# A change to a kernel

A Trainium2 kernel in Tile. Each change is traced through the code before it is run; then its result is given, and at the end why.

## The inputs

From the reference program:

~~~python
D_MODEL = 1024
BATCH = 1
SEQ = 1024
DEPTH = 1
ATT_HEADS = 8
ATT_KV_HEADS = 2
ATT_HEAD_DIM = 64
ATT_GROUP = ATT_HEADS // ATT_KV_HEADS
ATT_Q_DIM = ATT_HEADS * ATT_HEAD_DIM
ATT_KV_DIM = ATT_KV_HEADS * ATT_HEAD_DIM
WINDOW = 128
ATT_BLOCK = 128
ROPE_DIM = ATT_HEAD_DIM // 4
ROPE_THETA = 500000.0
GLA_HEADS = 4
GLA_KEY_DIM = D_MODEL // 2
GLA_VAL_DIM = D_MODEL
GLA_DK = GLA_KEY_DIM // GLA_HEADS
GLA_DV = GLA_VAL_DIM // GLA_HEADS
GLA_GATE_RANK = 16
GLA_GATE_NORM = 16.0
GLA_CHUNK = 64
N_EXPERTS = 16
EXPERT_FF = D_MODEL
CAPACITY_FACTOR = 2
PLE_DIM = 256
EPS = 1e-6
IN_SIZES = (ATT_Q_DIM, ATT_KV_DIM, ATT_KV_DIM,
            GLA_KEY_DIM, GLA_KEY_DIM, GLA_VAL_DIM, GLA_VAL_DIM,
            GLA_GATE_RANK, GLA_GATE_RANK, D_MODEL, D_MODEL)
IN_DIM = ATT_Q_DIM + 2 * ATT_KV_DIM + 2 * GLA_KEY_DIM + 2 * GLA_VAL_DIM + 2 * GLA_GATE_RANK + 2 * D_MODEL
kernel_name = "hybrid_swa_gla_ecmoe_block"
_drawn_inputs = setup_inputs
def setup_inputs(seed: int = 0) -> dict:
    key = jax.random.key(seed)
    ks = jax.random.split(key, 32)
    f32 = jnp.float32
    L, D = DEPTH, D_MODEL
    def w(k, shape, fan_in):
        return jax.random.normal(k, shape, f32) * (fan_in ** -0.5)
    def gain(k, shape):
        return 1.0 + 0.1 * jax.random.normal(k, shape, f32)
    x = jax.random.normal(ks[0], (BATCH, SEQ, D), f32)
    p = jax.random.normal(ks[1], (L, BATCH, SEQ, PLE_DIM), f32)
    offsets = jax.random.randint(ks[2], (BATCH, 1), 0, 1024, dtype=jnp.int32)
    positions = jnp.arange(SEQ, dtype=jnp.int32)[None, :] + offsets
    return {
        "x": x,
        "p": p,
        "positions": positions,
        "norm_mix": gain(ks[3], (L, D)),
        "w_in": w(ks[4], (L, D, IN_DIM), D),
        "gla_gate_up_fwd": w(ks[5], (L, GLA_GATE_RANK, GLA_KEY_DIM), GLA_GATE_RANK),
        "gla_gate_bias_fwd": 1.0 + 0.5 * jax.random.normal(ks[6], (L, GLA_KEY_DIM), f32),
        "gla_gate_up_bwd": w(ks[7], (L, GLA_GATE_RANK, GLA_KEY_DIM), GLA_GATE_RANK),
        "gla_gate_bias_bwd": 1.0 + 0.5 * jax.random.normal(ks[8], (L, GLA_KEY_DIM), f32),
        "attn_sink": 0.5 * jax.random.normal(ks[9], (L, ATT_HEADS), f32),
        "gla_norm": gain(ks[10], (L, GLA_VAL_DIM)),
        "w_branch_attn": w(ks[11], (L, ATT_Q_DIM, D), ATT_Q_DIM),
        "w_branch_gla": w(ks[12], (L, GLA_VAL_DIM, D), GLA_VAL_DIM),
        "w_out": w(ks[13], (L, D, D), D),
        "norm_ffn": gain(ks[14], (L, D)),
        "w_router": w(ks[15], (L, D, N_EXPERTS), D),
        "w_exp_gate": w(ks[16], (L, N_EXPERTS, D, EXPERT_FF), D),
        "w_exp_up": w(ks[17], (L, N_EXPERTS, D, EXPERT_FF), D),
        "w_exp_down": w(ks[18], (L, N_EXPERTS, EXPERT_FF, D), EXPERT_FF),
        "norm_ple": gain(ks[19], (L, D)),
        "w_ple_gate": w(ks[20], (L, D, D), D),
        "w_ple": w(ks[21], (L, PLE_DIM, D), PLE_DIM),
        "norm_final": gain(ks[22], (D,)),
    }
def setup_inputs(seed=0):
    import zlib
    import numpy as np
    out = dict(_drawn_inputs(seed))
    spreads = {}
    factors = {'attn_sink': 8.0, 'norm_ple': 3.221}
    for name, (base, spread) in spreads.items():
        noise = np.random.default_rng([zlib.crc32(name.encode()), seed]).standard_normal(out[name].shape)
        drawn = base * np.exp(spread * noise) if base else spread * noise
        out[name] = __import__('jax').numpy.asarray(drawn.astype(out[name].dtype))
    for name, factor in factors.items():
        out[name] = (out[name] * factor).astype(out[name].dtype)
    return out
~~~

## The kernel

This version passes the check below. Parts that the changes do not touch are left out, as marked.

~~~python
import math
from contextlib import ExitStack, contextmanager
from functools import partial
import concourse.bass as bass
import concourse.tile as tile
from concourse import mybir
from concourse._compat import with_exitstack
F32 = mybir.dt.float32
F32R = mybir.dt.float32r
BF16 = mybir.dt.bfloat16
I32 = mybir.dt.int32
U8 = mybir.dt.uint8
# ... lines 13 to 16 left out
X = mybir.AxisListType.X
T = 1024
NT = 8
D = 1024
KC = 8
EPS = 1e-6
NE = 16
# ... lines 24 to 30 left out
    def tile(self, shape, dt, behind=0, **kw):
        n = math.prod(shape[1:])
        if self.behind:
            at = behind // SIZE[dt]
            t = self.pool.tile([shape[0], n + self.behind // SIZE[dt]], dt, **kw)[:, at:at + n]
            return self.shaped(t, shape)
        per = 128 // SIZE[dt]
        if n % per == 0:
            return self.pool.tile(shape, dt, **kw)
        return self.shaped(self.pool.tile([shape[0], -(-n // per) * per], dt, **kw)[:, 0:n], shape)
# ... lines 41 to 56 left out
):
# ... lines 58 to 61 left out
    norm_ffn, w_router, w_eg, w_eu, w_ed = norm_ffn[0], w_router[0], w_eg[0], w_eu[0], w_ed[0]
    norm_ple, w_pg, w_ple = norm_ple[0], w_pg[0], w_ple[0]
    out = out[0]
    def pool(name, bufs=1, side=None, space=None, behind=0):
# ... lines 66 to 74 left out
    ctx.enter_context(tc.tile_pool(name="edge", bufs=1, side="right")).tile([128, 24], F32, name="edge")
    const = ctx.enter_context(pool("const"))
    small = ctx.enter_context(pool("small", bufs=3))
    ctx.enter_context(tc.tile_pool(name="edge_small", bufs=1)).tile([128, EDGE_SMALL], F32, name="edge_small")
    dram = ctx.enter_context(pool("dram", space=DRAM))
    ps = ctx.enter_context(pool("ps", bufs=2, space=PSUM))
    wraw = ctx.enter_context(pool("wraw", bufs=2))
    BUFS = {"mm": 2, "tr": 2, "a": 2, "b": 2}
    def bank(tag="mm"):
        return ps.tile([128, 512], F32, tag=tag, name="ps_" + tag, bufs=BUFS[tag])
    def bcast_row(ap1d, n):
        return bass.AP(tensor=ap1d.tensor, offset=ap1d.offset, ap=[[0, 128], [1, n]])
    in_order, behind = [False], [None]
    def on_pe(ins):
        if in_order[0]:
            if behind[0] is not None:
                tc.add_manual_dep(ins.ins, behind[0].name,
# ... lines 92 to 95 left out
    def matmul(*args, **kw):
        return on_pe(nc.tensor.matmul(*args, **kw))
    def turn(*args):
        return on_pe(nc.tensor.transpose(*args))
    def split(hi, lo, src, eng=nc.vector):
        return nc.scalar.copy(hi, src), eng.tensor_sub(lo, src, hi)
    def mm3(out_ps, sh, sl, mh, ml, start, stop):
        matmul(out_ps, sh, mh, start=start, stop=False)
        matmul(out_ps, sh, ml, start=False, stop=False)
        matmul(out_ps, sl, mh, start=False, stop=stop)
    def rstd_of(ssum, n, n_col=1, sp=None, eng=nc.vector):
        sp = sp or small
        shape = [128, n_col]
# ... lines 109 to 112 left out
        eng.tensor_scalar(t.bitcast(I32), v.bitcast(I32), 1, None, op0=ALU.logical_shift_right)
# ... lines 114 to 126 left out
    ident = const.tile([128, 128], F32, name="ident")
    nc.gpsimd.memset(ident, 1.0)
    nc.gpsimd.affine_select(ident, ident, pattern=[[1, 128]], compare_op=ALU.is_equal,
                            fill=0.0, base=0, channel_multiplier=-1)
# ... lines 131 to 139 left out
    gnorm, nfcol, plcol, posc = cols[:, 0:8], cols[:, 16:24], cols[:, 24:32], cols[:, 32:40]
# ... lines 141 to 152 left out
        pt = bank("a")
# ... lines 154 to 166 left out
    tok = const.tile([128, NT, 2], BF16, name="tok")
# ... lines 168 to 171 left out
    whl = ctx.enter_context(pool("whl", bufs=4, behind=256))
    def piece(loads, kc=KC, n=256, hl=None, cuts=1, eng=nc.vector, behind=0):
        raw = wraw.tile([128, kc, n], F32, tag="raw", name="raw")
        h, l = [(hl or whl).tile([128, kc, n], F32R, tag=x if hl else "hi", name=x, behind=behind)
                for x in ("wh", "wl")]
        for i in range(cuts):
            ks = slice(i * kc // cuts, (i + 1) * kc // cuts)
            for c0, ap in loads:
                nc.sync.dma_start(raw[:, ks, c0:c0 + ap.shape[1]], ap.rearrange("(c p) n -> p c n", p=128)[:, ks])
        for i in range(cuts):
            ks = slice(i * kc // cuts, (i + 1) * kc // cuts)
# ... lines 183 to 189 left out
    def proj_T(ps_ap, w, half, c0, src=None, nk=KC):
# ... lines 191 to 257 left out
        pt = bank("a")
# ... lines 259 to 275 left out
    with pool("wqp", behind=256) as wqp, pool("pro", bufs=2) as pro, pool("pro1") as pro1:
        nmix = gp.tile([128, D], F32, tag="sgr", name="nmix", bufs=2)
        ss = pro1.tile([128, NT], F32, name="ssx")
        xts = []
        def load_x(t):
            xt = pro.tile([128, D], F32, name="xt", bufs=4)
# ... lines 282 to 356 left out
    def z_proj():
        with pool("zw") as zw:
# ... lines 359 to 397 left out
            nc.vector.scalar_tensor_tensor(U[96:128], U[96:128].bitcast(F32), him[96:128], ul[96:128],
                                           op0=ALU.mult, op1=ALU.add)
    gate_proj(0, 0, new_sg)
    z_proj()
    with pool("lp") as lp:
        one = lp.tile([128, 128], F32, name="one")
        nc.gpsimd.memset(one, 1.0)
        for h in range(4):
# ... lines 406 to 409 left out
            for u in (3, 2, 1, 0):
                pp = bank("a")
# ... lines 412 to 419 left out
            for u in (3, 2, 1, 0):
                nc.vector.tensor_sub(lt[:, u], lm[:, u], lt[:, u])
                for c in range(4):
# ... lines 423 to 426 left out
                    nc.vector.tensor_tensor_scan(a, one, b, 0.0, op0=ALU.mult, op1=ALU.add)
# ... lines 428 to 436 left out
    def q_tile(t):
        pt = bank("tr")
        for c in range(4):
            turn(pt[:, c * 128:(c + 1) * 128], qts[t][:, c * 128:(c + 1) * 128], ident)
        qhl = ap2.tile([128, 2, 4, 128], F32R, name="qT")
        pt = pt.rearrange("p (c t) -> p c t", c=4)
# ... lines 443 to 448 left out
    def attn_block(b):
# ... lines 450 to 456 left out
        ks = slice(lo_b * 128, (hi_b + 1) * 128)
        n = nk * 128
        sinks = [v.rearrange("p (g c) -> p g c", g=2) for v in (sinkb, nsink)]
        for cp in range(2):
            cs = slice(2 * cp, 2 * cp + 2)
            sm = [[ap2.tile([128, 384], F32, name="sm", bufs=6) for _ in range(2)] for _ in range(2)]
            nmx = small.tile([128, 2, 2], F32, name="nmx")
            den = small.tile([128, 2, 2], F32, name="den")
            for c in range(2):
                hc = 2 * cp + c
                pss = [bank("a") for _ in range(2)]
                for g in range(2):
                    matmul(pss[g][:, 0:n], qhl[:, g, hc], kT_h[:, g, ks], start=True, stop=False)
                for g in range(2):
                    r = slice(g * 64, g * 64 + 64)
                    matmul(pss[g][:, 0:n], qhl[r, g, hc], kT_l[r, ks], start=False, stop=False)
# ... lines 473 to 477 left out
                for g in range(2):
                    nm = nmx[:, g, c:c + 1]
                    nc.vector.tensor_reduce(nm, pss[g][:, 0:n], axis=X, op=ALU.max, negate=True)
                    nc.vector.tensor_scalar(nm, nm, 0.125, sinks[1][:, g, hc:hc + 1], op0=ALU.mult, op1=ALU.min)
                    nc.scalar.activation(sm[g][c][:, 0:n], pss[g][:, 0:n], AF.Exp, bias=nm, scale=0.125,
# ... lines 483 to 489 left out
            for g in range(2):
                for c in range(2):
                    nc.vector.tensor_scalar(sm[g][c][:, 0:n], sm[g][c][:, 0:n], rd[:, g, c:c + 1],
                                            None, op0=ALU.mult)
            po = bank("b")[:, 0:256]
            for j in range(nk):
                pt = bank("tr")
                for g in range(2):
                    for c in range(2):
                        o = (g * 2 + c) * 128
                        turn(pt[:, o:o + 128], sm[g][c][:, j * 128:(j + 1) * 128], ident)
                pT = ap2.tile([128, 512], F32, name="PT", bufs=3)
                nc.scalar.copy(pT, pt)
                for g in range(2):
                    r = slice(g * 64, g * 64 + 64)
                    matmul(po[r], va[:, lo_b + j, r], pT[:, g * 256:g * 256 + 256],
                                     start=j == 0, stop=j == nk - 1)
            qs = slice((b % 4) * 128, (b % 4) * 128 + 128)
            split(ah[:, cs, qs], al[:, cs, qs], po.rearrange("p (c t) -> p c t", c=2))
    def m1_half(half, q):
        wba_v = w_ba.rearrange("(g c d) n -> g d c n", g=2, d=64)
        hs = slice(half * 512, half * 512 + 512)
        raw = wraw.tile([128, 4, 512], F32, tag="raw", name="raw")
        for g in range(2):
            nc.sync.dma_start(raw[g * 64:(g + 1) * 64], wba_v[g][:, :, q * 512:(q + 1) * 512])
        wh, wl = [whl.tile([128, 4, 512], F32R, tag="hi", name=x) for x in ("wh", "wl")]
        split(wh, wl, raw)
        for c2 in range(2):
            sg = gp.tile([128, 2, 512], F32, tag="sgr", name="sgr", bufs=2)
            rows = slice(q * 512 + c2 * 256, q * 512 + c2 * 256 + 256)
            nc.sync.dma_start(sg, sg_d[0, rows, hs].rearrange("(c p) t -> p c t", p=128))
            for c in range(2):
                pm = bank("mm")
                proj_T(pm, (wh, wl), 0, (c2 * 2 + c) * 128, src=atT[half], nk=4)
                nc.vector.scalar_tensor_tensor(sg[:, c], sg[:, c], 1.0, pm, op0=ALU.add, op1=ALU.mult)
            nc.gpsimd.dma_start(m1_d[rows, hs].rearrange("(c p) t -> p c t", p=128), sg)
    fill = {2: [lambda: gate_proj(0, 3, new_sg)], 3: [lambda: gate_proj(1, 0, new_sg)], 4: [lambda: gate_proj(1, 1, new_sg)], 5: [lambda: m1_half(0, 0)], 6: [lambda: m1_half(0, 1)]}
    q_tile(0)
    for b in range(NT):
# ... lines 529 to 531 left out
        for f in fill.get(b, ()):
# ... lines 533 to 542 left out
    def gla_head(h):
# ... lines 544 to 547 left out
        for u in range(4):
            pv = bank().rearrange("p (a n) -> p a n", a=2)
# ... lines 550 to 552 left out
            split(v_h[:, tt], v_l[:, tt], pv)
# ... lines 554 to 556 left out
        Q = {}
        def half_qk(half):
            qr = g1.tile([128, 512], F32, name="qr")
            kr = g1.tile([128, 512], F32, name="kr")
            pq = bank()
            proj_T(pq, w_qk, half, 0)
            nc.scalar.mul(qr, pq, 128.0 ** -0.5)
            pk = bank()
# ... lines 565 to 567 left out
        def quarter(u, qr, kr):
# ... lines 569 to 584 left out
            split(qf[0], qf[1], ep[:, 0])
            split(qb[0], qb[1], ep[:, 1])
            pt = bank("tr")
            for i in range(4):
                turn(pt[:, i * 128:(i + 1) * 128],
                                    en.rearrange("p d l -> p (d l)")[:, i * 128:(i + 1) * 128], ident)
# ... lines 591 to 593 left out
            split(ktk[0], ktk[1], pt4)
# ... lines 595 to 597 left out
        def state(prev, f, kv):
            w = g2.tile([128, 256], F32, name="st", bufs=2)
            if prev is None:
                nc.vector.tensor_copy(w, kv)
            else:
                nc.vector.scalar_tensor_tensor(w, prev[0], prev[1], kv, op0=ALU.mult, op1=ALU.add)
            sh = g2.tile([128, 256], F32R, name="sh", bufs=2)
            sl = g2.tile([128, 256], F32R, name="sl", bufs=2)
            nc.scalar.mul(sh, w, f)
            nc.vector.scalar_tensor_tensor(sl, w, f, sh.bitcast(F32), op0=ALU.mult, op1=ALU.subtract)
            return (w, f), (sh, sl)
        st, sp = None, None
# ... lines 610 to 617 left out
        def intra(u):
            ensure(u)
            _, _, ep, en, _ = Q[u]
            pa = bank("a").rearrange("p (d c l) -> p d c l", d=2, c=2)
# ... lines 622 to 631 left out
            split(amh, aml, am)
            AM[u] = amh, aml
        intra(3)
        for u in (3, 2, 1, 0):
            qf, qb, _, _, ktk = Q[u]
            amh, aml = AM[u]
            po = bank("b").rearrange("p (a n) -> p a n", a=2)
            for j in (1, 0):
# ... lines 640 to 642 left out
                pk = bank("a").rearrange("p (d n) -> p d n", d=2)
                if n > 0:
                    mm3(pk[:, 1], ktk[0][:, 1, j], ktk[1][:, 1, j], v_h[:, n], v_l[:, n], True, True)
# ... lines 646 to 648 left out
                    st, sp = state(st, f, pk[:, 1])
                if n < 7:
                    mm3(pk[:, 0], ktk[0][:, 0, j], ktk[1][:, 0, j], v_h[:, n], v_l[:, n], True, True)
# ... lines 652 to 654 left out
                mm3(po[:, j], amh[:, j], aml[:, j], v_h[:, n], v_l[:, n], True, old is None)
                if old is not None:
                    mm3(po[:, j], qb[0][:, ls], qb[1][:, ls], old[0], old[1], False, True)
            nc.scalar.copy(oa[:, 2 * u:2 * u + 2], po)
        w_r = piece([(0, w_in[:, C_RG + h * 256:C_RG + (h + 1) * 256])])
        w_g = gate_piece(1, 3) if h == 3 else None
        st, sp = None, None
        for n in range(1, 8):
            f = small.tile([128, 1], F32, name="ff")
            nc.vector.tensor_mul(f, egm[:, 0, n - 1:n], em[:, h, 0, n:n + 1])
            st, sp = state(st, f, kvf[:, n - 1])
            po = bank("b")
            qf = Q[n // 2][0]
            ls = slice((n % 2) * 128, (n % 2) * 128 + 128)
            mm3(po[:, 0:256], qf[0][:, ls], qf[1][:, ls], sp[0], sp[1], True, True)
            nc.vector.tensor_add(oa[:, n], po[:, 0:256], oa[:, n])
        rT = g2.tile([128, 2, T], F32, name="rT")
        for c in range(2):
            for half in range(2):
                pr = bank()
                proj_T(pr, w_r, half, c * 128)
                th = g2.tile([128, 512], F32, name="th")
                nc.scalar.activation(th, pr, AF.Tanh, scale=0.5)
                nc.vector.scalar_tensor_tensor(rT[:, c, half * 512:half * 512 + 512], th, 1.0, pr,
                                               op0=ALU.add, op1=ALU.mult)
        dst = rT if h < 3 else wraw.tile([128, 2, T], F32, tag="raw", name="raw")
        ss = small.tile([128, NT], F32, name="ss8")
        for n in range(NT):
            jk = g2.tile([128, 256], F32, tag="am", name="jk")
            nc.scalar.activation(jk, oa[:, n], AF.Square, accum_out=ss[:, n:n + 1])
        rs = rstd_of(ss, 256, NT)
        for n in range(NT):
            nc.vector.tensor_scalar(oa[:, n], oa[:, n], rs[:, n:n + 1], None, op0=ALU.mult)
        for c in range(2):
            for half in range(2):
                pt = bank("tr")
                for i in range(4):
                    turn(pt[:, i * 128:(i + 1) * 128],
                                        oa[:, half * 4 + i, c * 128:(c + 1) * 128], ident)
# ... lines 694 to 703 left out
    rawX = ctx.enter_context(pool("rawX", bufs=2))
    rawA = ctx.enter_context(pool("rawA", bufs=4))
    rawB = ctx.enter_context(pool("rawB", bufs=2))
    rawE = ctx.enter_context(pool("rawE", bufs=2))
    def slot(p, shape, dt=F32):
        return p.tile([128, *shape], dt, tag="hi" if p is whl else "raw", name="slot")
    def parts(raw, shape, pools, eng=nc.vector):
        hi, lo = [slot(p, shape, F32R) for p in pools]
        nc.scalar.copy(hi, raw)
        if eng is None:
            nc.vector.tensor_sub(lo[:, 0:2], raw[:, 0:2], hi[:, 0:2])
            nc.gpsimd.tensor_sub(lo[:, 2:4], raw[:, 2:4], hi[:, 2:4])
        else:
            eng.tensor_sub(lo, raw, hi)
        return hi, lo
    last_load = [None]
    def loaded(p, shape, ap, queue=nc.sync):
        raw = slot(p, shape)
        last_load[0] = queue.dma_start(raw, ap.rearrange("(c p) n -> p c n", p=128)).ins
        return raw
    def mpiece(w, k0, c0, rawp, pools, eng=nc.vector, gain=None, queue=nc.sync):
        raw = loaded(rawp, (4, 512), w[k0 * 128:(k0 + 4) * 128, c0:c0 + 512], queue)
        if gain is None:
            return parts(raw, (4, 512), pools, eng)
        hi, lo = [slot(p, (4, 512), F32R) for p in pools]
        for k in range(4):
            g = gain[:, k0 + k:k0 + k + 1]
            nc.scalar.mul(hi[:, k], raw[:, k], g)
            nc.vector.scalar_tensor_tensor(lo[:, k], raw[:, k], g, hi[:, k].bitcast(F32), op0=ALU.mult, op1=ALU.subtract)
        return hi, lo
    LL, AA = (whl, whl), (rawA, rawA)
    def bg_load(q, p):
        return loaded(p, (KC, 256), w_bg[:, q * 256:(q + 1) * 256])
    bg = [parts(bg_load(0, rawX), (KC, 256), LL)]
    oT = []
    for h, rp in enumerate((rawX, wraw, rawX)):
        oT.append(parts(loaded(rp, (2, T), oT_d[h * 256:(h + 1) * 256]), (2, T), AA if h < 2 else (rawB, rawB)))
    after_oT = last_load[0]
    oT.append(parts(oT_last, (2, T), (rawE, rawE)))
    with pool("sgp", bufs=2, side="right") as sgp:
        gate_proj(1, 3, lambda: [sgp.tile([128, 512], F32, name="sgh") for _ in range(2)], w_g)
    sA.close()
    rawC = ctx.enter_context(pool("rawC", bufs=4, side="right"))
    sM = ExitStack()
    mg = sM.enter_context(pool("mg", bufs=2, side="right"))
    mT = [slot(rawC, (KC, 256)) for _ in range(4)]
    for q in range(4):
        if q + 1 < 4:
            bg.append(parts(bg_load(q + 1, wraw if q == 0 else rawX), (KC, 256), LL))
        wh, wl = bg[q]
        rows = slice(q * 256, q * 256 + 256)
        sg2, m12, pms = [], [], {}
        for half in range(2):
# ... lines 757 to 759 left out
            with tc.issue_after(after_oT):
                nc.sync.dma_start(sg, sg_d[1, rows, hs].rearrange("(c p) t -> p c t", p=128))
                nc.sync.dma_start(m1, m1_d[rows, hs].rearrange("(c p) t -> p c t", p=128))
            sg2.append(sg)
            m12.append(m1)
        groups = [(half, c) for half in range(2) for c in range(2)]
        if q == 0:
            order = [(k, g) for k in range(KC) for g in groups]
        else:
            order = [(k, (half, c)) for half in range(2) for k in range(KC) for c in range(2)]
        for k, (half, c) in order:
            if k == 0:
                pms[half, c] = bank("b" if half else "mm")
            hs = slice(half * 512, half * 512 + 512)
            cs = slice(c * 128, c * 128 + 128)
            mm3(pms[half, c], wh[:, k, cs], wl[:, k, cs], oT[k // 2][0][:, k % 2, hs], oT[k // 2][1][:, k % 2, hs],
                k == 0, k == KC - 1)
            if k == KC - 1:
                sg = sg2[half][:, c]
                nc.vector.scalar_tensor_tensor(sg, sg, 1.0, pms[half, c], op0=ALU.add, op1=ALU.mult)
# ... lines 780 to 782 left out
    wo = {(0, 0): mpiece(w_out, 0, 0, wraw, LL)}
    for k, c, pl in ((1, 0, AA), (0, 1, AA), (1, 1, LL)):
        wo[k, c] = mpiece(w_out, 4 * k, 512 * c, wraw if c else rawX, pl)
    sM.close()
    TW = D + NE + 1
    h_d = dram.tile([T, D], F32, name="h_d")
    pw_d = dram.tile([T, D], F32, name="pw_d")
# ... lines 790 to 794 left out
    nffn = o2.tile([128, D], F32, name="nffn", bufs=1)
    nc.sync.dma_start(nffn, bcast_row(norm_ffn, D))
    wr = o1.tile([128, KC, 32], F32, name="wr")
    nc.vector.memset(wr, 0.0)
    nc.sync.dma_start(wr[:, :, 0:NE], w_router.rearrange("(c p) e -> p c e", p=128))
    affA = o1.tile([128, NT, NE], F32, name="affA")
    for k in range(KC):
# ... lines 802 to 809 left out
    def largest(src, dst, n):
        for r in range(n // 8):
            m8 = dst[:, 8 * r:8 * r + 8]
            nc.vector.max(m8, src)
            if r < n // 8 - 1:
                nc.vector.match_replace(out=src, in_to_replace=m8, in_values=src, imm_value=-1.0)
# ... lines 816 to 827 left out
    def joined(dst, a, b, free):
        n = a.shape[-1]
# ... lines 830 to 833 left out
    def beside(src, n, pairs):
        for a, b in pairs:
            nc.vector.tensor_copy(other[a * 32:a * 32 + 16, 0:n], src[b * 32:b * 32 + 16, 0:n])
# ... lines 837 to 849 left out
    def four_tiles():
# ... lines 851 to 854 left out
        merged(s[0:NE], other[0:NE], slice(0, NE), top)
    def two_tiles():
        s = sorted_tiles(4)
        beside(s, 128, ((0, 2),))
        s = merged(s[0:NE], other[0:NE], slice(0, NE), b2)
        merged(top[0:NE], s, slice(0, NE), top)
    def one_tile(t):
        s = sorted_tiles(t)
        beside(s, 64, ((0, 2),))
        return joined(cand[0][0:NE], s[0:NE, 0:64], other[0:NE, 0:64], top2[0:NE])
    top2 = o1.tile([128, 128], F32, name="top2")
    def msplit(t):
        hl = slot(rawB, (2, KC, 128), F32R)
        split(hl[:, 0], hl[:, 1], mT[t // 2][:, :, t % 2 * 128:t % 2 * 128 + 128])
        return hl
    def p_load(r, t0):
        nc.sync.dma_start(r, p[t0 * 128:(t0 + 4) * 128].rearrange("(c p) n -> p c n", p=128))
        return r
    def p_turned(raw, pT):
        for g in range(2):
            pt = bank("tr")
            for c in range(4):
                turn(pt[:, c * 128:(c + 1) * 128],
                                    raw[:, 2 * g + c // 2, c % 2 * 128:c % 2 * 128 + 128], ident)
            sl = slice(2 * g, 2 * g + 2)
            split(pT[:, 0, sl], pT[:, 1, sl], pt.rearrange("p (t c k) -> p t c k", t=2, c=2))
    def p_product(pw, pT, wp, i, halves=range(2)):
        for c in halves:
            cc = slice(c * 512, c * 512 + 512)
            po = bank("b")
            for k in range(2):
                mm3(po, pT[:, 0, i, k], pT[:, 1, i, k], wp[0][:, k, cc], wp[1][:, k, cc], k == 0, k == 1)
            nc.scalar.mul(pw[:, i % 2, cc], po, 0.5)
    hts, rss, logits, hl = {}, {}, {}, {0: msplit(0)}
    def w_half(t, c, between):
        tt = slice(t * 128, (t + 1) * 128)
        if c == 0:
            hts[t] = o2.tile([128, D], F32, name="ht")
            nc.sync.dma_start(hts[t], x[tt])
            if t + 1 < NT:
                hl[t + 1] = msplit(t + 1)
        ht = hts[t]
        mh, ml = hl[t][:, 0], hl[t][:, 1]
        po = bank("mm")
        for k in range(KC):
            if k in between:
                between[k]()
            w = wo[k // 4, c]
            mm3(po, mh[:, k], ml[:, k], w[0][:, k % 4], w[1][:, k % 4], k == 0, k == KC - 1)
        cc = slice(c * 512, c * 512 + 512)
        nc.vector.scalar_tensor_tensor(ht[:, cc], po, 0.5, ht[:, cc], op0=ALU.mult, op1=ALU.add)
        if c == 1:
            nc.gpsimd.dma_start(h_d[tt], ht)
            ss = small.tile([128, 1], F32, name="ss")
            junk = o2.tile([128, D], BF16, name="junk", bufs=1)
            nc.scalar.activation(junk, ht, AF.Square, accum_out=ss)
            rss[t] = rstd_of(ss, D)
    hTs = {}
    def h_turned(t):
        hT = hTs[t] = o2.tile([128, KC, 128], F32, name="hT", bufs=1)
        for g in range(2):
            pt = bank("tr")
            for c in range(4):
                turn(pt[:, c * 128:(c + 1) * 128],
                                    hts[t][:, (g * 4 + c) * 128:(g * 4 + c + 1) * 128], ident)
            nc.scalar.copy(hT[:, g * 4:g * 4 + 4], pt.rearrange("p (c t) -> p c t", c=4))
    def router(t):
        hT = hTs[t]
        pl = bank("a")
        for k in range(KC):
            g = slice(k % 4 * 32, k % 4 * 32 + 32)
            matmul(pl[g, 0:128], wr[:, k], hT[:, k], start=k < 4, stop=k >= 4)
        logits[t] = lg4 = o2.tile([128, 128], F32, name="lg4", bufs=1)
        nc.scalar.copy(lg4, pl[:, 0:128])
    def affinities(t):
        rs = rss[t]
        pa = bank("a")
        turn(pa[:, 0:128], logits[t], ident)
        lg = small.tile([128, NE], F32, name="lg")
        nc.vector.tensor_reduce(lg, pa[:, 0:128].rearrange("p (g e) -> p e g", g=4)[:, 0:NE], axis=X, op=ALU.add)
        nmx = small.tile([128, 1], F32, name="nmx1")
        nc.vector.tensor_reduce(nmx, lg, axis=X, op=ALU.max, negate=True)
        nc.vector.tensor_mul(nmx, nmx, rs)
        aff = affA[:, t]
        den = small.tile([128, 1], F32, name="den1")
        nc.scalar.activation(aff, lg, AF.Exp, bias=nmx, scale=rs, accum_out=den)
        rd = small.tile([128, 1], F32, name="rd1")
        nc.vector.reciprocal(rd, den)
        nc.vector.tensor_scalar(aff, aff, rd, None, op0=ALU.mult)
    def aff_turned(t):
        nonlocal placed
        aff, rs = affA[:, t], rss[t]
        pa = bank("a")
        turn(pa[0:NE, 0:128], aff, ident)
        n = 128 // cut[t]
        for q in range(cut[t]):
            to, by = cand[t][(group[t] + q) * 32:(group[t] + q) * 32 + NE], pa[0:NE, q * n:q * n + n]
            if q % 2 and t == NT - 1:
                nc.vector.tensor_copy(to, by)
            else:
                placed = nc.scalar.copy(to, by).ins
        xa = o2.tile([128, TW], F32, name="xa", bufs=1)
        nc.vector.tensor_mul(xa[:, 0:D], hts[t], nffn)
        nc.gpsimd.tensor_copy(xa[:, D:D + NE], aff)
        nc.gpsimd.tensor_copy(xa[:, D + NE:TW], rs)
        nc.gpsimd.dma_start(xn_d[t * 128:(t + 1) * 128], xa)
        if t == 3:
            four_tiles()
        elif t == 5:
# ... lines 964 to 970 stand in the diff
        if t:
            was = [{3: partial(h_turned, t - 1), 6: partial(router, t - 1)},
                   {1: partial(affinities, t - 1), (3 if t > 5 else 7): partial(aff_turned, t - 1)}]
# ... lines 974 to 990 stand in the diff
    p_half(0)
    for f, more in ((h_turned, (1,)), (router, (2,)), (affinities, (3, 4)), (aff_turned, (5, 6, 7))):
# ... lines 993 to 998 stand in the diff
    gtl = o1.tile([NE, 2, 128], F32, name="gtl")
    cg = o1.tile([NE, 2], F32, name="cg")
    larger(gtl[:, 0], top[0:NE], last)
    nc.vector.tensor_reduce(cg[:, 0:1], gtl[:, 0], axis=X, op=ALU.min)
    nc.vector.tensor_scalar(gtl[:, 1], gtl[:, 0], cg[:, 0:1], None, op0=ALU.is_gt)
    nc.vector.tensor_reduce(cg[:, 1:2], gtl[:, 1], axis=X, op=ALU.add)
# ... lines 1005 to 1010 stand in the diff
    tb = thr[:, 0:1].to_broadcast([128, NT, NE])
    nc.vector.tensor_tensor(msk[:, 0], affA, tb, op=ALU.is_gt)
    nc.vector.tensor_tensor(msk[:, 1], affA, tb, op=ALU.is_equal)
    pr = bank("a")
    prv = pr[:, 0:256].rearrange("p (a t e) -> p a t e", a=2, t=NT)
    matmul(pr[:, 0:256], tri, msk.rearrange("p a t e -> p (a t e)"), start=True, stop=False)
    for t in range(NT - 1):
        n = NT - 1 - t
# ... lines 1019 to 1024 stand in the diff
    nc.vector.tensor_tensor(sl0, pr[:, 0], msk[:, 0], op=ALU.mult)
    nc.vector.tensor_tensor(sl1, pr[:, 1], thr[:, 1:2].to_broadcast([128, NT, NE]), op=ALU.add)
    nc.vector.tensor_tensor(sl1, sl1, msk[:, 1], op=ALU.mult)
    nc.vector.tensor_tensor(posT, sl0, sl1, op=ALU.add)
    st = {}
    idxs = eg.tile([128, NE], I32, name="idxs", bufs=1)
    def tokens(e):
        oh = eg.tile([128, NT, 128], BF16, name="oh", bufs=1)
        nc.vector.tensor_tensor(oh, posT[:, :, e:e + 1].to_broadcast([128, NT, 128]),
# ... lines 1034 to 1040 stand in the diff
        return ins
    def gather(e):
        xg = st[e]["xg"] = eg.tile([128, TW], F32, name="xg", bufs=1)
        return nc.gpsimd.indirect_dma_start(
            out=xg, out_offset=None, in_=xn_d[:, :],
# ... lines 1046 to 1051 stand in the diff
    rawD = ctx.enter_context(pool("rawD"))
    cycle = [wraw] * 2 + [rawB] * 2 + [rawA] * 4 + [rawD] + [rawC] * 4 + [rawX] * 2
    n_pieces = [0]
    def next_pool():
        n_pieces[0] += 1
        return cycle[(n_pieces[0] - 1) % len(cycle)]
    def turned(src, th, tl, g, tag):
        pt = bank(tag)
        for c in range(4):
            turn(pt[:, c * 128:(c + 1) * 128],
                                      src[:, (g * 4 + c) * 128:(g * 4 + c + 1) * 128], ident)
        return split(th[:, g * 4:g * 4 + 4], tl[:, g * 4:g * 4 + 4], pt.rearrange("p (c t) -> p c t", c=4))
    def quarter_of(po, src, w, q):
        n = n_pieces[0]
        with tc.issue_after(gathered) if 12 <= n < 16 else ExitStack():
            raw = loaded(next_pool(), (2, D), w[q * 256:q * 256 + 256], nc.gpsimd if 12 <= n < 16 else nc.sync)
        hi, lo = [slot(rawE if n % 3 == 2 else whl, (2, D), F32R) for _ in range(2)]
        with ExitStack() as es:
            if n < 3:
                for ins in (found, placed):
                    es.enter_context(tc.issue_after(ins))
            lo_ins[0] = split(hi, lo, raw)[1].ins
        for k in range(2):
            kk = 2 * q + k
            for c in range(2):
                cc = slice(c * 512, c * 512 + 512)
                first, last = kk == 0, kk == KC - 1
                matmul(po[c], src[0][:, kk], hi[:, k, cc], start=first, stop=False)
                matmul(po[c], src[0][:, kk], lo[:, k, cc], start=False, stop=False)
                matmul(po[c], src[1][:, kk], hi[:, k, cc], start=False, stop=last)
    def hl_pair(po, name, **kw):
        return [po.tile([128, KC, 128], F32R, name=name + x, **kw) for x in ("_h", "_l")]
    n_banks, lo_ins = [0], [None]
    def two_banks():
        n_banks[0] += 1
        return [bank("mm" if n_banks[0] % 2 else "b") for _ in range(2)]
    def begin(e):
        st[e]["xt"] = hl_pair(e2, "xt")
        col = st[e]["col"] = eg.tile([128, NE + 1], F32, name="col", bufs=NE)
        for g in range(2):
            here, _ = turned(st[e]["xg"], *st[e]["xt"], g, "a")
        with tc.issue_after(here.ins):
            nc.scalar.copy(col, st[e]["xg"][:, D:TW])
    def gate(e, after):
        s = st[e]
        s["hid"] = e2.tile([128, D], F32, name="hid")
        pg = two_banks()
        for q in range(4):
            quarter_of(pg, s["xt"], w_eg[e], q)
            if q in after:
                after[q]()
        for c in range(2):
            cc = slice(c * 512, c * 512 + 512)
            nc.scalar.activation(s["hid"][:, cc], pg[c], AF.Silu, scale=s["col"][:, NE:NE + 1])
    def up(e, after):
        s = st[e]
        pu = two_banks()
        for q in range(4):
            quarter_of(pu, s["xt"], w_eu[e], q)
            if q in after:
                after[q]()
        for c in range(2):
# ... lines 1114 to 1121 stand in the diff
        s = st[e]
        pd = two_banks()
        for q in range(4):
            quarter_of(pd, s["hT"], w_ed[e], q)
            if q in after:
                after[q]()
        y = e2.tile([128, D], F32, name="y")
        for c in range(2):
            nc.scalar.mul(y[:, c * 512:c * 512 + 512], pd[c], s["col"][:, e:e + 1])
        nc.gpsimd.indirect_dma_start(out=h_d[:, :], in_=y, in_offset=None, compute_op=ALU.add,
                                     out_offset=bass.IndirectOffsetOnAxis(ap=s["idx"][:, 0:1], axis=0))
    def tokens_of(e, after=None):
        if e < NE:
            with tc.issue_after(after) if after else ExitStack():
                tokens(e)
    def ahead(e):
        if e < NE:
            begin(e)
        if e + 1 < NE:
            gather(e + 1)
    def first_tokens():
        tokens_of(1, lo_ins[0])
        gather(1)
# ... lines 1145 to 1223 stand in the diff
            nc.vector.scalar_tensor_tensor(sg, sg, 1.0, pw[:, cc], op0=ALU.add, op1=ALU.mult)
# ... lines 1225 to 1242 stand in the diff
        'norm_ple', 'w_ple_gate', 'w_ple', 'norm_final']
_OUTS = [((1, 1024, 1024), 'float32')]
def kernel(**inputs):
    import numpy as _np
    import concourse.bacc as _bacc
    import concourse.tile as _tile
    from concourse import mybir as _mybir
    from concourse.bass_utils import run_bass_kernel_spmd as _run
    nc = _bacc.Bacc("TRN2", target_bir_lowering=False, num_devices=1)
    arrays, args = {}, []
    for name in _INS:
        a = _np.ascontiguousarray(inputs[name])
        arrays[f"in_{name}_dram"] = a
        args.append(nc.dram_tensor(f"in_{name}_dram", a.shape, _mybir.dt.from_np(a.dtype), kind="ExternalInput").ap())
    for i, (shape, dtype) in enumerate(_OUTS):
        dt = _mybir.dt.from_np(_np.dtype(dtype))
        args.append(nc.dram_tensor(f"out_{i}_dram", shape, dt, kind="ExternalOutput").ap())
    with _tile.TileContext(nc) as tc:
        tile_hybrid_block(tc, *args)
    r = _run(nc, [arrays], core_ids=[0])
    got = tuple(r.results[0][f"out_{i}_dram"] for i in range(len(_OUTS)))
    return got[0]
~~~

## The check

Each version is built for the chip and then run in the instruction-level simulator with its race detector on. The run must end, and the outputs must be finite and agree with the reference within bounds. A version can fail by a data race, a semaphore race, a deadlock, NaN or inf, wrong values, a read of memory that it has not written, or a refusal by the build. The simulator fills memory that was never written with NaN and refuses most reads of bytes that still belong to an earlier tile. Tile gives a tile its slot at its first write; tiles of one tag take their slots in the order in which the code first writes them, while other ready work may be reordered; a deadlock over slots is found when the kernel is built. The race detector takes semaphore waits and drains, with what follows from them, as order. Queue order serves between TensorE's matmuls and transposes, except in the row-tile case below; on another engine it does not order a compute instruction's write after an earlier compute instruction's read, whatever the distance. It also counts as data races, when nothing orders them, two engines on one PSUM bank and 32-partition quadrant, reads included; two matmuls from different row tiles of one tiling mode into one bank and quadrant; and two Pool instructions in which different Q7 cores both read or both write the same 16 partitions, the cores being counted from each operand's start partition. A wait on an engine's compute instruction covers its earlier compute instructions. Most reads of SBUF or PSUM bytes last written under another tensor's name are refused, padding included.

## Change 1, to the kernel above

~~~diff
--- before.py
+++ after.py
@@ -964,7 +964,7 @@
             two_tiles()
         elif t == 6:
             merged(top[0:NE], one_tile(6), slice(0, NE), top)
-    placed = None
+    placed, pTs = None, []
     in_order[0] = True
     for t in range(NT):
         was = [{}, {}]
@@ -974,17 +974,19 @@
         for c in range(2):
             w_half(t, c, was[c])
         if t == 2:
-            p_raw = p_load(slot(rawX, (2, 4, 256))[:, 0], 0)
+            p_raw = slot(rawX, (2, 4, 256))
+            for i in range(2):
+                p_load(p_raw[:, i], 4 * i)
             wp = parts(loaded(rawX, (2, D), w_ple), (2, D), (rawC, rawC))
-        if t == 5:
-            pT = slot(rawC, (2, 4, 2, 128), F32R)
-            p_turned(p_raw, pT)
+        if t in (4, 5):
+            pTs.append(slot(rawC, (2, 4, 2, 128), F32R))
+            p_turned(p_raw[:, t - 4], pTs[-1])
     def p_half(n):
         nonlocal pw
         i, c = n // 2, n % 2
         if n % 4 == 0:
             pw = slot(rawX, (2, D))
-        p_product(pw, pT, wp, i, (c,))
+        p_product(pw, pTs[i // 4], wp, i % 4, (c,))
         if n % 4 == 3:
             nc.scalar.dma_start(pw_d[(i - 1) * 128:(i + 1) * 128].rearrange("(c p) n -> p c n", p=128), pw)
     pw = None
@@ -993,6 +995,8 @@
         f(NT - 1)
         for n in more:
             p_half(n)
+    for n in range(8, 12):
+        p_half(n)
     last = one_tile(NT - 1)
     sO.close()
     eg = ctx.enter_context(pool("eg", bufs=2))
@@ -1005,6 +1009,7 @@
     pt = bank("a")
     for i in range(2):
         turn(pt[:, i * NE:(i + 1) * NE], cg[:, i:i + 1].to_broadcast([NE, 128]), ident[0:NE, 0:NE])
+    p_half(12)
     thr = o1.tile([128, 2, NE], F32, name="thr")
     nc.vector.tensor_copy(thr, pt[:, 0:2 * NE].rearrange("p (i e) -> p i e", i=2))
     msk = o1.tile([128, 2, NT, NE], BF16, name="msk")
@@ -1019,6 +1024,8 @@
         for a in range(2):
             matmul(prv[:, a, t + 1:NT], ones, msk[:, a, t:t + 1].to_broadcast([128, n, NE]),
                              start=False, stop=t == NT - 2 and a == 1)
+    p_half(13)
+    p_half(14)
     pr = pr[:, 0:256].rearrange("p (a t e) -> p a t e", a=2, t=NT)
     sl0 = o1.tile([128, NT, NE], F32, name="sl0")
     sl1 = o1.tile([128, NT, NE], F32, name="sl1")
@@ -1034,7 +1041,7 @@
                                 iot.unsqueeze(1).to_broadcast([128, NT, 128]), op=ALU.is_equal)
         pi = bank("a")
         for t in range(NT):
-            nc.tensor.matmul(pi[:, 0:2], oh[:, t], tok[:, t], start=t == 0, stop=t == NT - 1)
+            (nc.tensor.matmul if e else matmul)(pi[:, 0:2], oh[:, t], tok[:, t], start=t == 0, stop=t == NT - 1)
         idx = idxs[:, e:e + 1]
         ins = nc.vector.tensor_scalar(idx, pi[:, 0:1], pi[:, 1:2], None, op0=ALU.add).ins
         st[e] = dict(idx=idx)
@@ -1046,6 +1053,7 @@
             in_offset=bass.IndirectOffsetOnAxis(ap=st[e]["idx"][:, 0:1], axis=0)).ins
     found = tokens(0)
     gathered = gather(0)
+    p_half(15)
     so1.close()
     sE = ExitStack()
     e2 = sE.enter_context(pool("e2", side="right"))
@@ -1114,8 +1122,25 @@
             cc = slice(c * 512, c * 512 + 512)
             nc.vector.scalar_tensor_tensor(s["hid"][:, cc], pu[c], s["col"][:, NE:NE + 1], s["hid"][:, cc],
                                            op0=ALU.mult, op1=ALU.mult)
+    def down_half(e, c, po, after=()):
+        s = st[e]
+        cc = slice(c * 512, c * 512 + 512)
+        for k2 in range(2):
+            n = n_pieces[0]
+            raw = loaded(next_pool(), (4, 512), w_ed[e][k2 * 512:k2 * 512 + 512, cc])
+            hi, lo = [slot(rawE if n % 3 == 2 else whl, (4, 512), F32R) for _ in range(2)]
+            split(hi, lo, raw)
+            for k in range(4):
+                kk = 4 * k2 + k
+                mm3(po, s["hT"][0][:, kk], s["hT"][1][:, kk], hi[:, k], lo[:, k], kk == 0, kk == KC - 1)
+            for f in after if k2 == 0 else ():
+                f()
+        nc.scalar.mul(s["y"][:, cc], po, s["col"][:, e:e + 1])
+        nc.gpsimd.indirect_dma_start(out=h_d[:, :].rearrange("t (c n) -> (t c) n", c=2), in_=s["y"][:, cc],
+                                     in_offset=None, compute_op=ALU.add,
+                                     out_offset=bass.IndirectOffsetOnAxis(ap=idx2[:, e % 2, c:c + 1], axis=0))
     def hidden_turned(e):
-        st[e]["hT"] = hl_pair(e2, "hT")
+        st[e]["hT"] = hl_pair(e2, "hT" if e < NE - 1 else "xt")
         for g in range(2):
             turned(st[e]["hid"], *st[e]["hT"], g, "tr")
     def down(e, after):
@@ -1145,79 +1170,91 @@
         tokens_of(2)
     begin(0)
     for e in range(NE):
-        last = {1: partial(hidden_turned, e)} if e == NE - 1 else {}
         gate(e, {1: partial(hidden_turned, e - 1)} if e else {0: first_tokens})
         up(e, {1: partial(tokens_of, e + 2)} if e else {2: partial(ahead, 1)})
-        if e:
-            down(e - 1, {0: partial(ahead, e + 1), **last})
-    down(NE - 1, {})
-    in_order[0] = False
-    def next_slot(shape, dt=F32):
-        return slot(next_pool(), shape, dt)
-    cycle, n_pieces = [rawC] * 4 + [rawX] * 2 + [wraw] * 2 + [rawE] * 2 + [rawB] * 2 + [rawD], [0]
-    pws = {}
-    p_raw = p_load(next_slot((2, 4, 256))[:, 0], 4)
-    wp = parts(loaded(next_pool(), (2, D), w_ple), (2, D), (next_pool(), next_pool()))
-    pT = next_slot((2, 4, 2, 128), F32R)
-    p_turned(p_raw, pT)
-    wg = {(k, 0): mpiece(w_pg, 4 * k, 0, next_pool(), LL, gain=plcol) for k in range(2)}
-    for i in range(4):
-        if i % 2 == 0:
-            pw = next_slot((2, D))
-        p_product(pw, pT, wp, i)
-        pws[4 + i] = pw[:, i % 2]
+        if 0 < e < NE - 1:
+            down(e - 1, {0: partial(ahead, e + 1)})
+    def turned_half(ht, nT, g):
+        pt = bank("tr")
+        for c in range(4):
+            turn(pt[:, c * 128:(c + 1) * 128], ht[:, (g * 4 + c) * 128:(g * 4 + c + 1) * 128], ident)
+        split(nT[0][:, g * 4:g * 4 + 4], nT[1][:, g * 4:g * 4 + 4], pt.rearrange("p (c t) -> p c t", c=4))
+    def rows(rp, src, t, cc=slice(None), r=None):
+        r = rp.tile([128, 2, D], F32, tag="raw", name="raw") if r is None else r
+        nc.sync.dma_start(r[:, :, cc], src[t * 128:(t + 2) * 128, cc].rearrange("(c p) n -> p c n", p=128))
+        return r
+    e0, e1 = NE - 2, NE - 1
+    po = two_banks() + two_banks()
+    idx2 = eg.tile([128, 2, 2], I32, name="idx2", bufs=1)
+    for e in (e0, e1):
+        for c in range(2):
+            nc.vector.tensor_scalar(idx2[:, e % 2, c:c + 1], st[e]["idx"], 2.0, float(c), op0=ALU.mult, op1=ALU.add)
+    for e, name in ((e0, "y"), (e1, "hid")):
+        st[e]["y"] = e2.tile([128, D], F32, name=name) if e == e0 else None
+    LO, HI = slice(0, 512), slice(512, D)
+    hs_, nTs = {}, {}
+    def first_rows():
+        st[e1]["y"] = e2.tile([128, D], F32, name="hid")
+    down_half(e0, 0, po[0], (partial(hidden_turned, e1), first_rows))
+    down_half(e1, 0, po[2])
+    down_half(e0, 1, po[1])
+    def first_turn(t):
+        nT = slot(whl, (2, KC, 128), F32R)
+        nTs[t] = nT[:, 0], nT[:, 1]
+        turned_half(hs_[t], nTs[t], 0)
+    r01 = rows(rawC, h_d, 0, LO)
+    hs_.update({0: r01[:, 0], 1: r01[:, 1]})
+    down_half(e1, 1, po[3], (partial(first_turn, 0),))
+    first_turn(1)
     sE.close()
     f2 = ctx.enter_context(pool("f2", bufs=2, side="right"))
-    hs_ = {}
-    def rows(src, t, n=2):
-        r = next_pool().tile([128, 2, D], F32, tag="raw", name="raw")
-        return r, nc.sync.dma_start(r[:, 0:n], src[t * 128:(t + n) * 128].rearrange("(c p) n -> p c n", p=128)).ins
-    def keep(d, t, n, r):
-        d.update({t + i: r[:, i] for i in range(n)})
-    r, first = rows(h_d, 0, 1)
-    keep(hs_, 0, 1, r)
-    with tc.issue_after(first):
-        wg.update({(k, 1): mpiece(w_pg, 4 * k, 512, next_pool(), AA, gain=plcol) for k in range(2)})
-        keep(pws, 0, 2, rows(pw_d, 0)[0])
-        keep(hs_, 1, 2, rows(h_d, 1)[0])
-        nfin = next_pool().tile([128, 2, D], F32, tag="raw", name="raw")[:, 0]
-        nc.sync.dma_start(nfin, bcast_row(norm_final, D))
-        for t in (2, 4, 6):
-            keep(hs_, t + 1, 2 if t < 6 else 1, rows(h_d, t + 1, 2 if t < 6 else 1)[0])
-            if t == 2:
-                keep(pws, t, 2, rows(pw_d, t)[0])
+    wg = {}
+    for k in range(2):
+        for c, pl in ((0, (wraw, rawB)), (1, AA)):
+            wg[k, c] = mpiece(w_pg, 4 * k, 512 * c, rawX, pl, gain=plcol)
+    nfin = slot(rawD, (2, D))[:, 0]
+    nc.sync.dma_start(nfin, bcast_row(norm_final, D))
+    pws = {}
+    for t in (0, 2):
+        r = rows(rawX, pw_d, t)
+        pws.update({t: r[:, 0], t + 1: r[:, 1]})
+    rows(rawC, h_d, 0, HI, r01)
+    for t in (2, 4, 6):
+        r = rows(rawC, h_d, t)
+        hs_.update({t: r[:, 0], t + 1: r[:, 1]})
+        if t > 2:
+            r = rows(rawE, pw_d, t)
+            pws.update({t: r[:, 0], t + 1: r[:, 1]})
     F = {}
-    def transposed(src, th, tl, g):
-        pt = bank("tr")
-        for c in range(4):
-            turn(pt[:, c * 128:(c + 1) * 128],
-                                src[:, (g * 4 + c) * 128:(g * 4 + c + 1) * 128], ident)
-        split(th[:, g * 4:g * 4 + 4], tl[:, g * 4:g * 4 + 4], pt.rearrange("p (c t) -> p c t", c=4))
     def front(t):
         ht = hs_[t]
-        nT = hl_pair(f2, "nT")
-        for g in range(2):
-            transposed(ht, *nT, g)
+        if t not in nTs:
+            nTs[t] = hl_pair(f2, "nT")
+            turned_half(ht, nTs[t], 0)
+        turned_half(ht, nTs[t], 1)
         junk = f2.tile([128, D], BF16, name="junk", bufs=1)
         ss = small.tile([128, 1], F32, name="ssf")
         nc.scalar.activation(junk, ht, AF.Square, accum_out=ss)
         rs = rstd_of(ss, D)
         rh = small.tile([128, 1], F32, name="rsh", bufs=4)
         nc.vector.tensor_scalar(rh, rs, 0.5, None, op0=ALU.mult)
-        F[t] = ht, nT, rh
-    def ple(t):
+        F[t] = rh
+    def columns(t):
+        return [(0, 512), (512, 256), (768, 256)] if t == NT - 1 else [(0, 512), (512, 512)]
+    def product(po, t, c0, n, ks):
+        for k in ks:
+            w = wg[k // 4, c0 // 512]
+            ws = slice(c0 % 512, c0 % 512 + n)
+            mm3(po[:, 0:n], nTs[t][0][:, k], nTs[t][1][:, k], w[0][:, k % 4, ws], w[1][:, k % 4, ws],
+                k == 0, k == KC - 1)
+    def ple(t, begun=None):
         tt = slice(t * 128, (t + 1) * 128)
-        ht, nT, rh = F[t]
-        pw = pws[t]
+        ht, rh, pw = hs_[t], F[t], pws[t]
         last = t == NT - 1
-        groups = [(0, 512), (512, 256), (768, 256)] if last else [(0, 512), (512, 512)]
         ss = small.tile([128, 3], F32, name="ss3")
-        for i, (c0, n) in enumerate(groups):
-            po = bank("mm")
-            for k in range(KC):
-                w = wg[k // 4, c0 // 512]
-                ws = slice(c0 % 512, c0 % 512 + n)
-                mm3(po[:, 0:n], nT[0][:, k], nT[1][:, k], w[0][:, k % 4, ws], w[1][:, k % 4, ws], k == 0, k == KC - 1)
+        for i, (c0, n) in enumerate(columns(t)):
+            po = begun[i] if begun else bank("b" if t % 2 else "mm")
+            product(po, t, c0, n, range(4 if begun else 0, KC))
             cc = slice(c0, c0 + n)
             sg = f2.tile([128, 512], F32, name="sg3")[:, 0:n]
             nc.scalar.activation(sg, po[:, 0:n], AF.Tanh, scale=rh)
@@ -1225,18 +1262,23 @@
             nc.vector.tensor_add(ht[:, cc], ht[:, cc], sg)
             nc.scalar.activation(sg, ht[:, cc], AF.Square, accum_out=ss[:, i:i + 1])
         sm = small.tile([128, 1], F32, name="ssm")
-        nc.vector.tensor_reduce(sm, ss[:, 0:len(groups)], axis=X, op=ALU.add)
+        nc.vector.tensor_reduce(sm, ss[:, 0:len(columns(t))], axis=X, op=ALU.add)
         rs = rstd_of(sm, D)
         for c in range(2):
             cc = slice(c * 512, c * 512 + 512)
             nc.vector.scalar_tensor_tensor(ht[:, cc], ht[:, cc], rs, nfin[:, cc], op0=ALU.mult, op1=ALU.mult)
             (nc.sync if last else nc.gpsimd).dma_start(out[tt, cc], ht[:, cc])
+    begun = {}
+    for t in range(2):
+        begun[t] = [bank("b" if t else "mm") for _ in range(2)]
+        for po, (c0, n) in zip(begun[t], columns(t)):
+            product(po, t, c0, n, range(4))
     front(0)
     front(1)
     for t in range(NT):
         if t + 2 < NT:
             front(t + 2)
-        ple(t)
+        ple(t, begun.get(t))
 _INS = ['x', 'p', 'positions', 'norm_mix', 'w_in', 'gla_gate_up_fwd', 'gla_gate_bias_fwd',
         'gla_gate_up_bwd', 'gla_gate_bias_bwd', 'attn_sink', 'gla_norm', 'w_branch_attn',
         'w_branch_gla', 'w_out', 'norm_ffn', 'w_router', 'w_exp_gate', 'w_exp_up', 'w_exp_down',
~~~

### Trace

1. Hunks, in order.
 - `placed, pTs = None, []`.
 - t==2: `p_raw` becomes one rawX slot holding both halves of p. t in (4, 5): two rawC slots for `pTs`.
 - `p_half` serves n 0..15. Halves 8..15 are spread over the threshold and token code, in bank tag b.
 - `tokens(0)` matmuls join the TensorE order chain.
 - `down_half` is new, with `idx2` in eg and a half-row scatter. `hT` of expert 15 takes tag xt, and `y` of expert 15 takes tag hid.
 - The tail no longer clears `in_order`. Slots come from fixed pools, `first_turn` uses whl, `begun` uses mm and b, and `ple` alternates mm and b.

2. p loads and turning. `p_load(p_raw[:, i], 4 * i)` writes rows 0..511 and 512..1023, so the slot (2,4,256) is full. `p_turned(p_raw[:, t - 4], ...)` reads index 0 at t=4 and 1 at t=5. Both were written at t=2.

3. rawC occupancy. The pool has 4 slots, all first held by `mT`. At t=2, `w_half(2,0)` has run `msplit(3)`, so mT[0] and mT[1] are free and `wp` takes both. At t=4, `msplit(5)` frees mT[2] and pTs[0] takes it. At t=5, pTs[1] needs a slot while wp_hi, wp_lo, pTs[0] and mT[3] are live. mT[3] is last read by `msplit(7)`, which is called in `w_half(6,0)`, later in the code. Is this a deadlock?

4. Following that wait: the turns of `p_turned` at t=5 write only the two tr banks, so the TensorE chain passes them. Only the `split` into pTs[1] is held. `msplit(7)` needs mT[3] and a rawB slot (2 slots, hl[5] and hl[6]). hl[5] ends with the matmuls of `w_half(5,1)`, which precede those turns in the chain. The copy and subtract of `msplit(7)` are on ScalarE and VectorE, unchained, and are the next rawB first write in order. They are ready and can go ahead of the held split. mT[3] is then freed, pTs[1] is written, and tr frees for `h_turned(5)`. No cycle, given that ready work may be reordered.

5. `p_half` indices. n=0: i=0, pTs[0], index 0. n=7: i=3, stores pw_d rows 256..511. n=8: i=4, pTs[1], index 0. n=15: i=7, index 3, stores rows 768..1023. `p_product` writes `pw[:, i % 2]`, and i%4 keeps the parity. New `pw` slots at n=0,4,8,12 use rawX, released by the store. `pr` stays open in its own bank of tag a while halves 13 and 14 write tag b. No bank is shared.

6. `tokens(0)` in the chain. Its matmuls come after p_half(14) and before p_half(15), in code order, with inputs `oh` and `tok` made earlier. `found` and `placed` feed `issue_after` on the splits of pieces n<3, whose matmuls follow p_half(15). All edges point backwards in the code.

7. Expert loop. e=14 runs `down(13)` with `ahead(15)`. e=15 runs gate, with `hidden_turned(14)` after q=1, and up. `two_banks` has been called 16+16+14=46 times, so the next two calls (47, 48) give mm and b. po[0], po[1] are mm; po[2], po[3] are b. Each tag has 2 slots, first written in order 0,2,1,3. That fits.

8. Tags of e2, one slot each. hT of 15 goes in tag xt: xt of 15 is last read by up(15), earlier. hT of 14 stays in its own tag through `down_half(e0,1)`. y of 15 goes in tag hid: hid of 15 is last read in `hidden_turned(e1)`, called before `first_rows` and before the scalar.mul that ends `down_half(e1,0)`. Closed.

9. `down_half` arithmetic. Each k2 loads 512 rows by 512 columns as (4,512), and kk = 4*k2+k matches the weight rows. start is at kk=0 and stop at 7. `idx2` = 2*idx+c, at most 2047, exact in fp32. The view of h_d is [2048,512] with row pitch 512, so row 2t+c is columns c*512 onward of token t. Both operands of the offset arithmetic are in SBUF on VectorE, which is legal.

10. Ordering of accumulates on h_d. The Trainium skill page "DMA: Bandwidth & Descriptors" says an accumulating DMA loses other writes unless the earlier semaphore is waited for. Each scatter names the whole of h_d as output, so Tile orders every pair, and orders the r01 read after the three earlier ones. Is r01 LO final then? Half 0 of experts 14 and 15 has been added, and the remaining scatter touches only odd rows of the view. HI is read after it.

11. Pieces and pools. n runs 184..191; modulo 15 the pools are rawA×4, rawD, rawC×3. r01 takes a rawC slot before n=190 and 191; 4 slots suffice. n=191 has n%3==2 and uses rawE; n=190 uses two whl slots. `first_turn(0)` and `(1)` take two whl slots of 4.

12. Tail holdings. wraw 2 and rawB 2 for wg c=0; rawA 4 for c=1; rawD nfin; rawX carries four raws, then pws 0..3; rawC r01 plus t=2,4,6, four; rawE pws 4..7, two. All exact, none over.

13. Partial tiles. `first_turn` reads columns 0..511 of r01 and writes nT chunks 0..3. `product(..., range(4))` reads chunks 0..3 only. `front` turns chunks 4..7 after the HI load, and `ple` continues with range(4,8), with start false, in the same banks. No unwritten read.

14. `in_order` now stays true. f2 has 2 slots of nT, and t=2 calls `front(4)` before `ple(2)`, with nT 2 and 3 live. Does the chain lock? The 8 turns of front(4) need only the two tr banks, which front(3)'s splits release. The chain then reaches `ple(2)`'s matmuls, which free nT 2 for the held splits. front(5) needs tr after that, again behind completed work. Of the three blocks at t=7 in tag b, the third waits for the first block's reads.

15. Space. eg gains one 128-byte tile, e2 gains no new tag, and f2 keeps its tags. The total cannot be formed from the printed lines; growth is small.

16. Weighing. No certain fault was found. The riskiest new access is the fifth rawC demand at t=5, closed by `msplit(7)` being free to run once `w_half(5,1)` is through. Next are the nT wait under the chain and the half-row scatter view. The forecast is a pass, with residual risk in a slot deadlock.

Verdict before the run: it passes the check (chance of passing: 82 in 100).

### Result

The version passed the check.

## Why change 1 passed

A near version deadlocked:

~~~text
DeadlockException: Deadlock detected!
Tile hT_h_14254 (needed by I-14261, InstTensorCopy from kernel.py::101) is waiting for a slot of tag 'hT_h' (without tag= or offset=, a tile's tag is its name) of pool 'e2' (bufs=1); all of that tag's slots are held by hT_h_14096.
Tile slot_14353 (needed by I-14355, InstTensorCopy from kernel.py::101) is waiting for a slot of tag 'hi' of pool 'whl' (bufs=4); all of that tag's slots are held by slot_14295, slot_14296, slot_14313, slot_14314.
If the tiles on a line above must be live at the same time, raise bufs= for their tag or give some of them another tag.
  line 1302, in kernel: with _tile.TileContext(nc) as tc:
~~~

From that version to this one:

~~~diff
--- before.py
+++ after.py
@@ -1141,5 +1141,5 @@
                                      out_offset=bass.IndirectOffsetOnAxis(ap=idx2[:, e % 2, c:c + 1], axis=0))
     def hidden_turned(e):
-        st[e]["hT"] = hl_pair(e2, "hT")
+        st[e]["hT"] = hl_pair(e2, "hT" if e < NE - 1 else "xt")
         for g in range(2):
             turned(st[e]["hid"], *st[e]["hT"], g, "tr")
~~~

The delicate place is the interleaved tail of the last two experts. `hidden_turned(e1)` runs inside `down_half(e0, 0, ...)`, so expert 15's `hT` is written while expert 14's is still needed by the later `down_half(e0, 1, po[1])`. Pool `e2` has one slot per tag.

In the near version both pairs used the tags `hT_h` and `hT_l`. The split from expert 15 waited for expert 14's last reader. Those matmuls stand behind `down_half(e1, 0, po[2])` in the TensorE chain (`in_order[0] = True`, `tc.add_manual_dep`), and that half reads expert 15's `hT`. That is a cycle.

The message shows it: `hT_h_14254` waits, and the only slot is held by `hT_h_14096`. It also shows `slot_14353` waiting on four `whl` slots. Likely these are the four of pieces 186 and 187, held by expert 15's matmuls, and the waiter belongs to piece 189; 188 uses `rawE`.

`hl_pair(e2, "hT" if e < NE - 1 else "xt")` removes the cycle. Expert 15 was the last user of `xt_h` and `xt_l`, and its last read is in `up(15)`, ahead of the new write.

The deciding rule comes from the code and the message: two tiles live at once need two slots, and a forced order must not put the releasing reader behind the waiter.

The trace in hindsight. The forecast was right. Step 8 decided it: "xt of 15 is last read by up(15), earlier" and expert 14's `hT` lives "through `down_half(e0,1)`". It did not spell out the cycle that one shared tag would make, and step 16 left this place out of its ranking.

Step 5 is false in "`pr` stays open in its own bank of tag a while halves 13 and 14 write tag b". Both halves follow the loop whose last matmul carries `stop=t == NT - 2 and a == 1`, so the group is closed and only unread. The conclusion stands.

The build settles the slot doubts of steps 3, 4 and 14. The simulator accepts step 10's ordering, which rested on how Tile tracks `h_d`; no chip run is shown.

To carry over. When two consumers' halves are interleaved under a forced TensorE order, list for each single-slot tag which tile is still to be read later, and check that the new tile's first consumer is not chained ahead of that reader.
